# A change to a kernel

A Trainium2 kernel in raw Bass. Each change is traced through the code before it is run; then its result is given, and at the end why.

## The inputs

From the reference program:

~~~python
D_MODEL = 2048
BATCH = 1
SEQ = 256
DEPTH = 1
HEAD_DIM = 128
N_HEADS_TOTAL = D_MODEL // HEAD_DIM
N_HEADS_A = N_HEADS_TOTAL // 2
N_HEADS_B = N_HEADS_TOTAL - N_HEADS_A
DIFF_QK_DIM = HEAD_DIM // 2
WIDTH_A = N_HEADS_A * HEAD_DIM
WIDTH_B = N_HEADS_B * HEAD_DIM
MIX_WIDTH = WIDTH_A + WIDTH_B
IN_PROJ_WIDTH = 3 * WIDTH_A + 3 * WIDTH_B
DILATED_PATTERNS = ((128, 1), (512, 4), (2048, 16))
D_FF = -(-8 * D_MODEL // (3 * 256)) * 256
ROPE_THETA = 10000.0
RMS_EPS = 1e-6
Q_BLOCK = 128
CHUNK = 64
ROPE_THETA_2 = 500000.0
N_MEM = 256
EPS = 1e-6
MLA_HEADS = 8
MLA_NOPE = 128
MLA_ROPE = 64
MLA_V = 128
MLA_Q_LORA = 512
MLA_KV_LORA = 256
DSA_HEADS = 8
DSA_HEAD_DIM = 128
DSA_ROT = DSA_HEAD_DIM // 4
IDX_HEADS = 16
IDX_DIM = 64
IDX_ROT = IDX_DIM // 4
TOPK_MAX = 256
X_HEADS = 4
X_HEAD_DIM = 128
D_FF_2 = 4 * D_MODEL
MIX_WIDTH_2 = MLA_HEADS * MLA_V + DSA_HEADS * DSA_HEAD_DIM
D_IN = int(sum(IN_SPLITS))
_drawn_inputs = setup_inputs
def setup_inputs(seed=0):
    out = dict(first_inputs(seed))
    for name, value in second_inputs(seed + 1).items():
        if name != "x":
            out[name + "_2"] = value
    return out
def setup_inputs(seed=0):
    import zlib
    import numpy as np
    out = dict(_drawn_inputs(seed))
    spreads = {}
    factors = {'g_out_a': 2.715,
     'lambda_q1': 2.81,
     'lambda_k1': 8.0,
     'lambda_q2': 8.0,
     'g_subln_b': 3.432,
     'g_mix_2': 2.994,
     'g_cq_2': 8.0,
     'g_ckv_2': 8.0,
     'g_cross_2': 8.0,
     'g_mem_2': 8.0,
     'g_mlp_2': 9.739,
     'g_final_2': 7.868}
    for name, (base, spread) in spreads.items():
        noise = np.random.default_rng([zlib.crc32(name.encode()), seed]).standard_normal(out[name].shape)
        drawn = base * np.exp(spread * noise) if base else spread * noise
        out[name] = __import__('jax').numpy.asarray(drawn.astype(out[name].dtype))
    for name, factor in factors.items():
        out[name] = (out[name] * factor).astype(out[name].dtype)
    return out
~~~

## The kernel

This version passes the check below. Parts that the changes do not touch are left out, as marked.

~~~python
import numpy as np
import concourse.bass as bass
from concourse import mybir
F32 = mybir.dt.float32
F32R = mybir.dt.float32r
I32 = mybir.dt.int32
ALU = mybir.AluOpType
ACT = mybir.ActivationFunctionType
AX = mybir.AxisListType.X
P = 128
S = 256
MT = S // P
D = 2048
KD = D // P
DFF1, DFF2 = 5632, 8192
IN1, IN2 = 6144, 5008
BANK = 512
RAW, SPLIT = 8, 4
TILE = 1024
# ... lines 20 to 25 left out
KB = 1024
# ... lines 27 to 36 left out
O_CQ, O_CKV, O_KR, O_QD, O_KD, O_VD, O_QI, O_KI, O_WI = 0, 512, 768, 832, 1856, 2880, 3904, 4928, 4992
# ... lines 38 to 54 left out
    def __init__(self, sem, step=1):
        self.sem, self.step, self.n, self.values, self.counted = sem, step, 0, {}, False
    def next(self, *name):
        self.n += self.step
        self.values[name] = self.n
        return self.sem, self.step
    def at(self, *name):
        return self.sem, self.values[name] if self.counted else 1
# ... lines 63 to 69 left out
def build(nc, a, out):
# ... lines 71 to 73 left out
    for name, size in (("raw", 32 * KB), ("whi", 16 * KB), ("wlo", 16 * KB), ("x", 16 * KB), ("h", 32 * KB),
                       ("big", 64 * KB), ("acc", 16 * KB), ("rope", 8 * KB), ("mem", 8 * KB), ("small", 7 * KB + 256)):
        plan[name] = (at_, size)
        at_ += size
    def sb(name, region, off, shape, dt=F32):
        start, size = plan[region]
        n = 4 * int(np.prod(shape))
        assert off + n <= size, (name, off, n, size)
        return nc.alloc_sbuf_tensor_at(name, [P] + list(shape), dt, offset=start + off)
    raw = [sb(f"raw{r}", "raw", 4 * KB * r, [TILE]) for r in range(RAW)]
    whi = [sb(f"whi{r}", "whi", 4 * KB * r, [TILE], F32R) for r in range(SPLIT)]
    wlo = [sb(f"wlo{r}", "wlo", 4 * KB * r, [TILE], F32R) for r in range(SPLIT)]
    x = sb("x_res", "x", 0, [MT, D])
    h_both = sb("h_both", "h", 0, [2, KD, S], F32R)
    h_hi, h_lo = h_both[:, 0, :, :], h_both[:, 1, :, :]
    acc = [sb(f"ada_acc{i}", "acc", 8 * KB * i, [D]) for i in range(2)]
    kxT = sb("cross_kT", "mem", 0, [4, S])
    vx = sb("cross_v", "mem", 4 * KB, [MT, 512])
# ... lines 92 to 128 left out
    hid2 = sb("hidden2_T", "big", 0, [DFF2 // P, S])
    sg1 = sb("silu_gate", "big", 58 * KB, [MT, BANK])
    up_lo = [sb(f"up_low_part{i}", "acc", 8 * KB * i, [4, S]) for i in range(2)]
    up_sum = [sb(f"up_sum{i}", "acc", 8 * KB * i + 4 * KB, [4, S]) for i in range(2)]
    row_root = sb("root_in_all_rows", "mem", 0, [S])
    root_diag = sb("root_diagonals", "mem", KB, [MT, P])
    ones_up = sb("ones_for_root", "mem", 2 * KB, [P])
    src_hi = [sb(f"src_hi{i}", "rope", KB * i, [S], F32R) for i in range(4)]
    src_lo = [sb(f"src_lo{i}", "rope", 4 * KB + KB * i, [S], F32R) for i in range(4)]
# ... lines 138 to 144 stand in the diff
    ang = sb("angles", "h", 3 * KB, [MT, NROT])
    rnd = sb("turns", "h", 5 * KB, [MT, NROT])
    angr = sb("reduced", "h", 7 * KB, [2, MT, NROT])
    lamv = sb("lambda_rows", "h", 10 * KB, [4, 64])
    sil_t = sb("silu_tmp", "h", 11 * KB, [KD])
    post_tmp = [sb(f"post_tmp{m}", "big", (24 + 8 * m) * KB, [D]) for m in range(MT)]
    half_junks = [sb(f"half_junk{m}", "h", (24 + 4 * m) * KB, [TILE]) for m in range(MT)]
# ... lines 152 to 174 left out
    KM = [mla_k0[:, :, :], pj[:, :, O_QD + 512:O_QD + 1024]]
    VM = [mla_v0[:, :, :], pj[:, :, O_KD + 512:O_KD + 1024]]
    QM = [pj[:, :, O_VD:O_VD + 512], pj[:, :, O_VD + 512:O_VD + 1024]]
# ... lines 178 to 188 left out
    ps = nc.alloc_psum_tensor("ps", [P, 8, BANK], F32)
    def r32(ap):
        return ap.bitcast(F32)
    weights = []
    def col_tiles(w, nk, c0, width=BANK):
        n0 = len(weights)
        for j in range(nk // 2):
            rows = w[2 * j * P:(2 * j + 2) * P, c0:c0 + width]
            weights.append((rows.rearrange("(k p) n -> p k n", p=P), width))
        return n0
    def row_tiles(w, *orders):
        n0 = len(weights)
        for half, order in enumerate(orders):
            for kt in order:
                weights.append((w[kt * P:(kt + 1) * P, half * TILE:(half + 1) * TILE], 0))
        return n0
# ... lines 205 to 224 left out
    def slot_2(kind, i, w, nk, c0, width=BANK):
# ... lines 226 to 247 left out
    slot2_at = {n0 - BEAT2: x for x, (_, _, n0, _, _) in enumerate(SLOTS2)}
    slot2_of = {n - BEAT2: x for x, (_, _, n0, nk, _) in enumerate(SLOTS2) for n in range(n0, n0 + nk // 2)}
    IN2_X = {i: x for x, (kind, i, _, _, _) in enumerate(SLOTS2) if kind == "in2"}
    QB_X = {i: x for x, (kind, i, _, _, _) in enumerate(SLOTS2) if kind == "qb"}
    QX_ORDER = [(0, 0), (0, 1), (1, 0), (0, 2), (0, 3), (1, 1), (1, 2), (1, 3)]
    N_QX = len(weights)
    for half, j in QX_ORDER:
# ... lines 255 to 262 stand in the diff
    ACC_OF = (0, None, 1, 1, 0, 1)
    ada_at = {n: [] for n in range(N_END)}
    ADA_FIRST = [0, 1, 2, 3, 4, 5]
    for i in range(6, 64):
        ada_at[(i - 6) // 2].append(i)
# ... lines 268 to 274 left out
    IN_LAST = (4, 12, 20, 28)
# ... lines 276 to 288 left out
    BANKS = {"attn": ((0, 2), (4, 6)), "ffn": ((0, 6), (2, 4)), "mix": ((0, 2), (4, 6)), "cross": ((0, 2), (4, 6)), "mlp": ((0, 4), (2, 6))}
# ... lines 290 to 296 left out
    w_fetch, ada_fetch = {}, {}
    def fetch_weight(n):
        w_fetch[n] = len(fetches)
# ... lines 300 to 302 left out
        fetches.append(("ada", i))
    for i in ADA_FIRST[:4]:
        fetch_ada(i)
    fetch_weight(0)
    for i in ADA_FIRST[4:]:
# ... lines 308 to 317 stand in the diff
        return signals[-1]
    s_raw = [signal(f"s_raw{r}", 16) for r in range(RAW)]
    s_parc, s_park, s_parl, s_par, s_parg, s_mem, s_x, s_gfin, s_out = (signal(n, 16) for n in ("s_par_c", "s_par_k", "s_par_l", "s_par", "s_par_g", "s_mem", "s_x", "s_gfin", "s_out"))
    s_hi, s_lo, s_mm, s_ada = (signal(n) for n in ("s_hi", "s_lo", "s_mm", "s_ada"))
    s_srch, s_srcl = signal("s_src_hi"), signal("s_src_lo")
    s_v, s_a, s_g = signal("s_vector_own"), signal("s_scalar_own"), signal("s_pool_own")
    s_vec2, s_half, s_one, s_ones, s_ct, s_c, s_colt, s_cols, s_sile, s_sil1, s_lam, s_lame, s_ang, s_trig = (
        signal(n) for n in ("s_vec2_zeroed", "s_minus_half", "s_one", "s_ones", "s_c_transposed", "s_c", "s_cols_transposed", "s_cols", "s_silu_exp", "s_silu",
                            "s_lambda_sums", "s_lambda_exp", "s_angles", "s_trig"))
# ... lines 327 to 334 left out
        signal(n) for n in ("s_qk_transposed", "s_qk_copied", "s_scores", "s_maxima", "s_exps", "s_weights", "s_p_transposed",
                            "s_p_copied", "s_pv", "s_out_vector", "s_out_scalar"))
# ... lines 337 to 339 left out
    s_y, s_yf, s_xa, s_half0 = signal("s_rows_done"), signal("s_rows_read"), signal("s_x_added"), signal("s_first_half_read")
    s_ge, s_gm, s_um, s_hidt, s_hide = (signal(n) for n in ("s_gate_exp", "s_gate_product", "s_up_product", "s_hidden_transposed", "s_hidden_copied"))
    s_upr, s_ups, s_uph = signal("s_up_low_part"), signal("s_up_sum"), signal("s_up_squared")
    s_rdg, s_rsp, s_rrow = signal("s_root_diagonals"), signal("s_root_spread"), signal("s_root_rows")
    s_twv, s_twt, s_twc = signal("s_keys_twice"), signal("s_keys_transposed"), signal("s_keys_copied")
    s_qit, s_qie, s_ixs, s_ixr, s_ixv = (signal(n) for n in ("s_idx_q_transposed", "s_idx_q_copied", "s_idx_scores", "s_idx_relu", "s_idx_summed"))
    s_ltv, s_ltt, s_lth, s_ltl = (signal(n) for n in ("s_latents", "s_latents_transposed", "s_latents_hi", "s_latents_lo"))
# ... lines 347 to 352 stand in the diff
    for g in range(4):
        QT, KT = (w[:, :].rearrange("p (u n) -> p u n", u=4) for w in work1[:2])
        qk = lambda base, g=g: [(mu * S + m * P, proj[:, m, base + 512 * mu + P * g:base + 512 * mu + P * (g + 1)]) for mu in range(2) for m in range(MT)]
        units.append(dict(
            name=f"B{g}", p=1, par=g % 2, diff=True, normed=True, nkts=(1, 2), scale=64 ** -0.5, buf=work1, q=qk(3072), k=qk(4096),
# ... lines 358 to 398 left out
    def mix2_parts(kt, n=1):
# ... lines 400 to 424 left out
    def sync_program(Y):
# ... lines 426 to 429 left out
        for f, (kind, i) in enumerate(fetches):
# ... lines 431 to 441 left out
            if kind == "w":
                src, width = weights[i]
                dst = raw[r][:, 0:2 * width].rearrange("p (k n) -> p k n", k=src.shape[1]) if width else raw[r][:, :]
                if i in w_also:
                    also, c0 = w_also[i]
                    Y.dma_start(dst[:, :, c0:width], also).then_inc(*s_raw[r].next(f))
                    dst = dst[:, :, 0:c0]
            elif i < 64:
                _, c, kt = ADA[i]
                src = a["w_ada"][0][kt * P:(kt + 1) * P, 0:2 * D].rearrange("p (t n) -> p t n", t=2)[:, :, c * BANK:(c + 1) * BANK]
                dst = raw[r][:, :].rearrange("p (t n) -> p t n", t=2)
            else:
                part, kt, half = ADA[i]
# ... lines 455 to 461 left out
        for b in range(2):
            for c in range(2):
                Y.wait_ge(*(s_fin.at(1, 1, b) if c else s_fina.at(1, b)))
                c0 = c * TILE + b * BANK
                Y.dma_start(out[0, P:S, c0:c0 + BANK], x[:, 1, c0:c0 + BANK]).then_inc(*s_out.next(1, c, b))
        Y.wait_ge(*s_out.now())
    def pool_program(G):
# ... lines 469 to 487 left out
        def rows(name, slot):
            for m in range(MT):
                G.wait_ge(*s_sqs.at(name, m))
                root(slot + m, 1, 1.0 / D, name, m)
        rows("x", 0)
        rows("mem", 2)
        def own(ins):
            ins.then_inc(*s_g.next())
            G.wait_ge(*s_g.now())
# ... lines 497 to 527 left out
        G.wait_ge(*s_sqs.at("final", 1, 0))
        G.wait_ge(*s_sqs.at("final", 1, 1, 0))
        own(G.tensor_tensor(sq[:, s0:s0 + 1], sq[:, s0:s0 + 1], sq[:, s0 + 2:s0 + 3], ALU.add))
        G.wait_ge(*s_sqs.at("final", 1, 1, 1))
        own(G.tensor_tensor(sq[:, s0:s0 + 1], sq[:, s0:s0 + 1], sq[:, LAST_SLOT:LAST_SLOT + 1], ALU.add))
        root(s0, 1, 1.0 / D, "final", 1)
    def tensor_program(T):
# ... lines 535 to 538 left out
        def products(dst, ah, al, bh, bl, first, last):
            T.matmul(dst, ah, bh, start=first, stop=False)
            T.matmul(dst, al, bh, start=False, stop=False)
            return T.matmul(dst, ah, bl, start=False, stop=last)
        def col_tile(n, j, nk, b0, hi, lo, between=None):
            width = weights[n][1]
            T.wait_ge(*s_lo.at(n))
            wh, wl = whi[n % SPLIT], wlo[n % SPLIT]
            for kk in range(2):
                k, c = 2 * j + kk, slice(kk * width, (kk + 1) * width)
                for m in range(MT):
                    c_m = slice(m * P, (m + 1) * P)
                    ins = products(ps[:, b0 + m, 0:width], hi[:, k, c_m], lo[:, k, c_m], wh[:, c], wl[:, c], k == 0, k == nk - 1)
                    if kk == 1 and m == 1:
                        ins.then_inc(*s_mm.next(n))
                    if between:
                        between(2 * kk + m)
        def half_tile(name, n, half, hi, lo, ms, first, last, columns=(0, 1)):
            wh, wl = whi[n % SPLIT], wlo[n % SPLIT]
            for m in ms:
                for i in columns:
# ... lines 560 to 566 stand in the diff
                    ready(c)
                T.wait_ge(*s_lo.at(n0 + c))
                ins = half_tile(name, n0 + c, 1, *parts(c), (0,), c == nk, c == 2 * nk - 1)
            ins.then_inc(*s_y.next(name, 0))
# ... lines 571 to 589 stand in the diff
                ins = T.transpose(ps[:, b + k // 2, (k % 2) * S + m * P:(k % 2) * S + (m + 1) * P], x[:, m, (4 * g + k) * P:(4 * g + k + 1) * P], ident[:, :])
            ins.then_inc(*s_nt.next(i, g, m))
        def second_blocks(i, j):
            if j == 0:
                for m in range(MT):
                    T.wait_ge(*s_xa.at(i - 1, m, 1))
# ... lines 596 to 599 left out
        def ada_sums(part, bank, quarters=(0, 1, 2, 3)):
            for q in quarters:
                if q == 0:
                    T.wait_ge(*s_ada.at(PART_AT[part] + 31))
                for k in range(4 * q, 4 * q + 4):
                    ins = T.matmul(ps[:, bank, k:k + 1], acc[ACC_OF[part]][:, k * P:(k + 1) * P], one[:, :], start=True, stop=True)
                if q == 3:
                    ins.then_inc(*s_adat.next(part))
# ... lines 608 to 647 left out
        def unit_p(u):
            sc = u["buf"][2:]
            n_out, step = (2, 2) if u["diff"] else (4, 1)
            for t in range(MT):
                nk = u["nkts"][t] * P
                T.wait_ge(*s_pr.at(u["name"], t))
                for kt in range(u["nkts"][t]):
                    for i in range(n_out):
                        c0 = i * step * nk + kt * P
# ... lines 657 to 669 left out
        def unit_pv_turned(u):
            b0 = 4 * u["p"]
            for t in range(MT):
                T.wait_ge(*s_pe.at(u["name"], t))
                pT = u["buf"][1 - t][:, :].rearrange("p (k n) -> p k n", k=2)
                for i in range(4):
                    c0 = (i % 2) * S + t * P
# ... lines 677 to 722 left out
        for n in range(40):
            between = None
            if n - 2 in IN_LAST:
                between = lambda q, c=IN_LAST.index(n - 2): q > 1 and ada_block_sums(c, q - 2)
            if n - 3 in IN_LAST:
                between = lambda q, c=IN_LAST.index(n - 3): q < 2 and ada_block_sums(c, q + 2)
# ... lines 729 to 807 left out
        def ffn_sums(half, quarters=range(4)):
# ... lines 809 to 817 left out
        def ffn_transposes(m, pairs):
            for j in pairs:
                for k in range(2):
                    for r in (range(MT) if m == "both" else (m,)):
                        c0 = k * S + r * P if m == "both" else k * P
                        ins = T.transpose(ps[:, FFN_BANKS[m][j], c0:c0 + P], norm_x[r][:, (2 * j + k) * P:(2 * j + k + 1) * P], ident[:, :])
                ins.then_inc(*s_nt.next(H_FFN, m, j))
        def ffn_first(j, m):
# ... lines 826 to 828 left out
            wh, wl = whi[n % SPLIT], wlo[n % SPLIT]
# ... lines 830 to 911 left out
        def latents(kind):
            bank, blocks = (4, (4, 5)) if kind == "kv" else (4, range(4))
# ... lines 914 to 966 left out
        for t in range(-24, N_WO2 - BEAT2):
            kind, i, n0, nk, _ = SLOTS2[slot2_of[t]]
# ... lines 969 to 1001 left out
        def quad_tile(n, half, j, between):
            T.wait_ge(*s_lo.at(n))
            wh, wl = whi[n % SPLIT], wlo[n % SPLIT]
# ... lines 1005 to 1036 left out
        def ox_tile(c):
            T.wait_ge(*s_lo.at(N_OX + c))
            half_tile("cross", N_OX + c, 0, *ox_parts(c), range(MT), c == 0, c == 3).then_inc(*s_mm.next(N_OX + c))
        for q, (half, j) in enumerate(QX_ORDER):
# ... lines 1041 to 1054 left out
        T.wait_ge(*s_lo.at(N_OX + 1))
# ... lines 1056 to 1058 left out
        half_tile("cross", N_OX + 1, 0, *ox_parts(1), (1,), False, False).then_inc(*s_mm.next(N_OX + 1))
# ... lines 1060 to 1062 left out
        def first_blocks():
            for m in range(MT):
                T.wait_ge(*s_xa.at(3, m, 0))
# ... lines 1066 to 1069 left out
        def up_tile(n, j, banks):
            T.wait_ge(*s_lo.at(n))
            wh, wl = whi[n % SPLIT], wlo[n % SPLIT]
# ... lines 1073 to 1077 left out
            ins.then_inc(*s_mm.next(n))
        for i in range(DFF2 // BANK):
            for j in range(8):
                if i == 0:
                    T.wait_ge(*s_hl.at(H_UP, max(j, 1)))
                    if j == 0:
                        T.wait_ge(*s_xa.at(3, 0, 1))
# ... lines 1085 to 1087 left out
                elif j == 0:
                    T.wait_ge(*s_ups.at(i - 2))
                up_tile(N_UP2[i] + j, j, UP_BANKS[i % 2])
                if i == 0:
                    second_blocks(H_UP, j)
                if i == 0 and j == 7:
                    T.wait_ge(*s_hl.at(H_UP, 7))
# ... lines 1095 to 1113 stand in the diff
        def post(b0, dst, width, *name):
            A.activation(dst, ps[:, b0:b0 + 2, 0:width], ACT.Copy).then_inc(*s_post.next(*name))
        def h_group(i, g, pairs, gain, shift, xT=None, halves=(0, 1)):
            for n in halves:
                k = 4 * g + 2 * n
                if n == 0 and xT is None:
# ... lines 1120 to 1144 left out
        def ffn_square(m, c):
            A.wait_ge(*s_xa.at(0, m, c))
            square(x_half(m, c), (0, 6)[c] + m, norm_x[m][:, c * TILE:(c + 1) * TILE], "ffn", m, c)
        def ffn_scaled(m):
            A.wait_ge(*s_rsq.at("ffn", m))
            A.activation(norm_x[m][:, TILE:], x[:, m, TILE:], ACT.Copy, scale=sq2[:, m:m + 1]).then_inc(*s_nxa.next(H_FFN, m))
        def source(name, c, n0, srcT):
            if c >= 4:
                A.wait_ge(*s_mm.at(n0 + c - 4))
            A.activation(src_hi[c % 4][:, :], srcT[:, c % (srcT.shape[1]), :], ACT.Copy).then_inc(*s_srch.next(name, c))
        def x_square(i, name, m, c, junk):
            A.wait_ge(*s_xa.at(i, m, c))
            A.wait_ge(*s_sqs.now())
            square(x_half(m, c), X_SLOT[name] + 2 * c + m, junk, name, m, c)
        def y_square(name, m, c, n0, nk, junk):
            A.wait_ge(*(s_mm.at(n0 + nk - 1) if c == 0 else s_y.at(name, 0) if m == 0 else s_mm.at(n0 + 2 * nk - 1)))
# ... lines 1161 to 1167 left out
        def unit_step(u, step):
            name, b0 = u["name"], 4 * u["p"]
            QT, KT, sc0, sc1 = u["buf"]
            if step == 1:
                last = "r" if "qr" in u else "k" if u["k"] else "q"
                A.wait_ge(*s_qkt.at(name, "q"))
                A.activation(QT[:, :].rearrange("p (b n) -> p b n", b=2), ps[:, b0:b0 + 2, :], ACT.Copy).then_inc(*s_qke.next(name, "done" if last == "q" else "q"))
                if u["k"]:
                    A.wait_ge(*s_qkt.at(name, "k"))
                    A.activation(KT[:, :].rearrange("p (b n) -> p b n", b=2), ps[:, b0 + 2:b0 + 4, :], ACT.Copy).then_inc(*s_qke.next(name, "done" if last == "k" else "k"))
                if last == "r":
                    A.wait_ge(*s_qkt.at(name, "r"))
                    A.activation(qrT[:, :, :].rearrange("p j n -> p (j n)"), ps[:, b0, :], ACT.Copy).then_inc(*s_qke.next(name, "done"))
# ... lines 1181 to 1343 left out
        nk = DFF1 // P
# ... lines 1345 to 1360 left out
        def post_2(x):
            kind, i, _, _, width = SLOTS2[x]
# ... lines 1363 to 1370 left out
            else:
                g, c0 = i // 2, 2 * P * (i % 2)
                heads = ps[:, b0:b0 + 2, 0:width].rearrange("p m (h n) -> p m h n", h=2)
                first, second = (KM[g], VM[g]) if kind == "kvb" else (QM[g], None)
                A.activation(first[:, :, c0:c0 + 2 * P].rearrange("p m (h n) -> p m h n", h=2), heads[:, :, :, 0:P], ACT.Copy)
                second = second[:, :, c0:c0 + 2 * P].rearrange("p m (h n) -> p m h n", h=2) if kind == "kvb" else qr[:, :, 2 * i:2 * i + 2, :]
# ... lines 1377 to 1390 left out
        def latent_square(m, i):
            c0, w = ((O_CQ, 512), (O_CKV, 256))[i]
# ... lines 1393 to 1441 left out
        for c in range(29):
            ahead(min(N_WO2 + c + 3, N_WO2 + 31))
            if c == 0:
                A.wait_ge(*s_mm.at(N_WO2 - 1))
# ... lines 1446 to 1451 left out
        def cross_post(u):
            A.wait_ge(*s_mm.at(N_QX + (4, 7)[u["g"]]))
            c0 = 2 * u["g"] * P
            scaled_post(6 * u["g"], qx[:, :, c0:c0 + 2 * P], 2 * P, "cross", "qx", u["g"])
        def cross_q(u):
            A.wait_ge(*s_qkt.at(u["name"], "q"))
            A.activation(u["qT"][:, 0:2 * S], ps[:, u["bank"], :], ACT.Copy).then_inc(*s_qke.next(u["name"], "done"))
# ... lines 1459 to 1464 left out
        def cross_p(u, t):
            A.wait_ge(*s_pt.at(u["name"], t))
            A.activation(u["pT"][t][:, 0:4 * P], ps[:, u["bank"] + t, :], ACT.Copy).then_inc(*s_pe.next(u["name"], t))
        def cross_o(u):
            A.wait_ge(*s_o.at(u["name"], 1))
            A.activation(ox_hi[:, 2 * u["g"]:2 * u["g"] + 2, :].rearrange("p k n -> p (k n)"), ps[:, u["bank"], :], ACT.Copy).then_inc(*s_oxh.next(u["g"]))
# ... lines 1471 to 1502 left out
        def up_low(i):
            A.wait_ge(*s_mm.at(N_UP2[i] + 7))
            if i > 1:
                A.wait_ge(*s_ups.at(i - 2))
            for a in range(2):
                ins = A.activation(up_lo[i % 2][:, 2 * a:2 * a + 2, :], up_half(i, a, S), ACT.Copy)
            ins.then_inc(*s_upr.next(i))
# ... lines 1510 to 1515 stand in the diff
                if i == 0 and j in (1, 2):
                    h_group(H_UP, 1 + j, X_BANKS[H_UP], g_mlp, None)
                if i == 0 and j in (3, 4):
# ... lines 1519 to 1525 stand in the diff
                        A.activation(row_root[:, :], ps[:, 2, 0:S], ACT.Copy).then_inc(*s_rrow.next())
                    up_low(i - 1)
# ... lines 1528 to 1545 stand in the diff
        A.wait_ge(*s_fin.at("xg", 0))
        A.activation(x_half(0, 0), xg[:, 0, :], ACT.Copy, scale=root(0)).then_inc(*s_fina.next(0))
        for b in range(2):
            A.wait_ge(*s_xa.at(4, 1, 1, b))
            A.wait_ge(*s_sqs.now())
            square(last_piece(b)[0], (X_SLOT["final"] + 3, LAST_SLOT)[b], out_junk[1][:, 0:BANK], "final", 1, 1, b)
        A.wait_ge(*s_rsq.at("final", 1))
        A.wait_ge(*s_fin.at("xg", 1))
        for b in range(2):
            c_b = slice(b * BANK, (b + 1) * BANK)
            A.activation(x[:, 1, c_b], xg[:, 1, c_b], ACT.Copy, scale=root(1)).then_inc(*s_fina.next(1, b))
# ... lines 1557 to 1566 stand in the diff
            V.wait_ge(*s_raw[f % RAW].at(f))
            dst = acc[ACC_OF[part]][:, half * TILE:(half + 1) * TILE]
            src, c = raw[f % RAW][:, :], sil[:, kt:kt + 1]
            if kt == 0:
                V.wait_ge(*(s_adat.at("in", 3) if part in (2, 4) else s_adat.at(2) if part == 3 else s_adat.at("ffn", 1)))
                V.tensor_scalar(dst, src, c, None, ALU.mult).then_inc(*s_ada.next(i))
            else:
                V.wait_ge(*s_ada.at(i - 2))
                V.scalar_tensor_tensor(dst, src, c, dst, ALU.mult, ALU.add).then_inc(*s_ada.next(i))
        def ada_block(i):
            _, c, kt = ADA[i]
            f = ada_fetch[i]
            V.wait_ge(*s_raw[f % RAW].at(f))
# ... lines 1580 to 1584 left out
            else:
                V.wait_ge(*s_ada.at(i - 2))
                V.scalar_tensor_tensor(dst, src, w, dst, ALU.mult, ALU.add).then_inc(*s_ada.next(i))
# ... lines 1588 to 1594 left out
        def first_gain(c):
            V.wait_ge(*s_adat.at("in", c))
            bank, k = 6 + c % 2, 4 * c
            V.tensor_tensor(mod[:, k:k + 4], ps[:, bank, 0:4], cols[:, C_BADA + k:C_BADA + k + 4], ALU.add)
            own(V.tensor_tensor(mod[:, 16 + k:20 + k], ps[:, bank, 4:8], cols[:, C_BADA + 16 + k:C_BADA + 20 + k], ALU.add))
            V.scalar_tensor_tensor(gsc[:, k:k + 4], mod[:, 16 + k:20 + k], 1.0, cols[:, C_GPRE + k:C_GPRE + k + 4], ALU.add, ALU.mult).then_inc(*s_gsc.next("in", c))
            V.wait_ge(*s_gsc.at("in", c))
        def own(ins):
            ins.then_inc(*s_v.next())
            V.wait_ge(*s_v.now())
        def modulation(part, bank):
            V.wait_ge(*s_adat.at(part))
            V.tensor_tensor(mod[:, part * 16:part * 16 + 16], ps[:, bank, 0:KD], cols[:, C_BADA + part * 16:C_BADA + part * 16 + 16], ALU.add).then_inc(*s_mod.next(part))
        def gate_diagonal(part, gcol, step):
            if step == 0:
                V.wait_ge(*s_mod.at(part))
                own(V.tensor_tensor(gsc[:, :], mod[:, part * 16:part * 16 + 16], cols[:, gcol:gcol + 16], ALU.mult))
            else:
                V.tensor_tensor(diag[part][:, :, :], ident[:, :].unsqueeze(1).to_broadcast([P, KD, P]),
                                gsc[:, :].unsqueeze(2).to_broadcast([P, KD, P]), ALU.mult).then_inc(*s_diag.next(part))
# ... lines 1615 to 1650 left out
        def source(name, c, srcT):
            V.wait_ge(*s_srch.at(name, c))
            V.tensor_tensor(src_lo[c % 4][:, :], srcT[:, c % (srcT.shape[1]), :], r32(src_hi[c % 4][:, :]), ALU.subtract).then_inc(*s_srcl.next(name, c))
        def x_add(i, name, m, c, n0, nk):
            V.wait_ge(*(s_mm.at(n0 + nk - 1) if c == 0 else s_y.at(name, 0) if m == 0 else s_mm.at(n0 + 2 * nk - 1)))
            V.tensor_tensor(in_banks(x_half(m, c)), in_banks(x_half(m, c)), y_half(name, m, c), ALU.add).then_inc(*s_xa.next(i, m, c))
# ... lines 1657 to 1661 left out
        def gate_rest(i, name, m, first, between=None):
# ... lines 1663 to 1906 left out
        nk = DFF1 // P
# ... lines 1908 to 1940 left out
        def latents(i, kind):
            for m in range(MT):
                c0, w = ((O_CQ, 512), (O_CKV, 256))[i]
# ... lines 1944 to 1959 left out
        def mla_rope(g, m):
            if m == 0:
                V.wait_ge(*s_post.at("b2", QB_X[2 * g + 1]))
            part = qr[:, m, 4 * g:4 * g + 4, :]
# ... lines 1964 to 2031 left out
            own(V.tensor_copy(sc, ps[:, u["bank"] + t, :]))
            own(V.tensor_reduce(c, sc.rearrange("p (u n) -> p u n", u=2), AX, ALU.max))
            V.tensor_scalar(c, c, -u["scale"], None, ALU.mult).then_inc(*s_ng.next(u["name"], t))
        def cross_sums(u, t):
# ... lines 2036 to 2039 left out
            V.tensor_tensor(sc, sc, r.unsqueeze(2).to_broadcast([P, 2, S]), ALU.mult).then_inc(*s_pr.next(u["name"], t))
        def cross_o(u):
            V.wait_ge(*s_oxh.at(u["g"]))
            hi, lo = (part[:, 2 * u["g"]:2 * u["g"] + 2, :].rearrange("p k n -> p (k n)") for part in (ox_hi, ox_lo))
            V.tensor_tensor(lo, ps[:, u["bank"], :], r32(hi), ALU.subtract).then_inc(*s_oxl.next(u["g"]))
# ... lines 2045 to 2071 left out
        def up_sums(i):
# ... lines 2073 to 2078 left out
            ins.then_inc(*s_ups.next(i))
        def up_positive(i):
            u = up_sum[i % 2]
            V.wait_ge(*s_rrow.at())
            V.wait_ge(*s_ups.at(i))
            V.scalar_tensor_tensor(u[:, :, :], u[:, :, :], 0.0, row_root[:, :].unsqueeze(1).to_broadcast([P, 4, S]), ALU.max, ALU.mult).then_inc(*s_uph.next(i))
        for i in range(DFF2 // BANK):
            for j in range(8):
                low(N_UP2[i] + j + ((1, 1, 2, 2, 2, 2, 2, 2)[j] if i == 0 else 2))
# ... lines 2088 to 2094 stand in the diff
                        V.wait_ge(*s_rsq.at("mlp", m))
                        ins = V.tensor_scalar(root_diag[:, m, :], ident[:, :], sq2[:, X_SLOT["mlp"] + m:X_SLOT["mlp"] + m + 1], None, ALU.mult)
                    ins.then_inc(*s_rdg.next())
                if i and j == 1:
                    up_sums(i - 1)
                if i and j == 2:
# ... lines 2101 to 2119 stand in the diff
            cols_b, bank = last_piece(b)
            V.wait_ge(*(s_mm.at(N_END - 1) if b else s_y.at("mlp", 1)))
            V.tensor_tensor(cols_b, cols_b, bank, ALU.add).then_inc(*s_xa.next(4, 1, 1, b))
        V.wait_ge(*s_rsq.at("final", 1))
        for b in range(2):
            cols_b, _ = last_piece(b)
            V.scalar_tensor_tensor(cols_b, cols_b, root(1), g_row[:, TILE + b * BANK:TILE + (b + 1) * BANK], ALU.mult, ALU.mult).then_inc(*s_fin.next(1, 1, b))
# ... lines 2127 to 2155 left out
~~~

## The check

Each version is built for the chip and then run in the instruction-level simulator with its race detector on. The run must end, and the outputs must be finite and agree with the reference within bounds. A version can fail by a data race, a semaphore race, a deadlock, NaN or inf, wrong values, a read of memory that it has not written, or a refusal by the build. The simulator fills memory that was never written with NaN and refuses most reads of bytes that still belong to an earlier tile.

## Change 1, to the kernel above

~~~diff
--- before.py
+++ after.py
@@ -138,7 +138,10 @@
     gated = sb("gated_first_half", "acc", 0, [MT, TILE])
     x_junk = [sb(f"x_junk{m}", "big", (24 + 4 * m) * KB, [TILE]) for m in range(MT)]
     out_junk = [sb(f"out_junk{m}", "acc", (8 + 4 * m) * KB, [TILE]) for m in range(MT)]
-    xg = sb("x_gained", "h", 0, [MT, TILE])
+    xg = sb("x_gained", "mem", 0, [MT, TILE])
+    raw_blocks = sb("raw_blocks", "raw", 0, [RAW // 2, 4, BANK])
+    b_sum = sb("weight_block_sums", "mem", 0, [4, BANK])
+    a_sum = sb("row_block_sums", "h", 28 * KB, [4, P])
     vec1 = sb("vec_rows1", "h", 0 * KB, [P])
     vec2 = sb("vec_rows2", "h", 1 * KB, [P])
     inv = sb("inv_freq", "h", 2 * KB, [NROT])
@@ -255,8 +258,26 @@
         weights.append((a["w_q_cross_2"][0][4 * j * P:(4 * j + 4) * P, half * S:(half + 1) * S].rearrange("(k p) n -> p k n", p=P), BANK))
     N_OX = row_tiles(a["w_o_cross_2"][0], range(4), range(4))
     N_UP2 = [col_tiles(a["w_up_2"][0], KD, i * BANK) for i in range(DFF2 // BANK)]
-    N_D2 = row_tiles(a["w_down_2"][0], range(DFF2 // P), range(DFF2 // P))
+    N_D2 = len(weights)
+    SEVEN = (3, 7, 11, 15, 19, 23, 27)
+    D2 = []
+    for half in range(2):
+        for q in range(DFF2 // P // 2):
+            row_tiles(a["w_down_2"][0], *([[]] * half + [(2 * q, 2 * q + 1)]))
+            if q in SEVEN:
+                D2 += [(half, SEVEN.index(q), part) for part in range(4)]
+                weights += [(None, 0), (None, 0)]
+            else:
+                D2 += [(half, None, 2 * q), (half, None, 2 * q + 1)]
     N_END = len(weights)
+    D2_HALF, D2_ALL = [half for half, _, _ in D2].index(1), len(D2)
+    assert N_END == N_D2 + D2_ALL
+    D2_AT = {(half, s, part): i for i, (half, s, part) in enumerate(D2) if s is not None}
+    D2_SRC = [i for i, (_, s, part) in enumerate(D2) if s is None or part in (0, 3)]
+    SRC_SLOT = {i: k % 4 for k, i in enumerate(D2_SRC)}
+    SRC_WAS = {i: D2_SRC[k - 4] for k, i in enumerate(D2_SRC) if k >= 4}
+    a_hi = [sb(f"row_sums_hi{s}", "h", 4 * KB * s, [4, P], F32R) for s in range(len(SEVEN))]
+    a_lo = [sb(f"row_sums_lo{s}", "h", 4 * KB * s + 2 * KB, [4, P], F32R) for s in range(len(SEVEN))]
     ADA = [(None, c, kt) for c in range(4) for kt in range(KD)]
     ADA += [(part, kt, half) for part in range(2, 6) for kt in range(KD) for half in range(2)]
     PART_AT = {part: 32 * part for part in range(2, 6)}
@@ -308,10 +329,34 @@
         fetch_ada(i)
     fetch_weight(1)
     for n in range(N_END):
-        if n + 2 < N_END:
+        if n + 2 < N_END and weights[n + 2][0] is not None:
             fetch_weight(n + 2)
         for i in ada_at[n]:
             fetch_ada(i)
+    def pair_blocks(half, s):
+        r = w_fetch[N_D2 + D2_AT[half, s, 0]] % RAW
+        assert r % 2 == 0 and w_fetch[N_D2 + D2_AT[half, s, 1]] % RAW == r + 1
+        return raw_blocks[:, r // 2, :, :]
+    def weight_source(n):
+        half, s, part = D2[n - N_D2] if n >= N_D2 else (0, None, 0)
+        if s is None:
+            return raw[w_fetch[n] % RAW][:, 0:2 * weights[n][1] or TILE]
+        rb = pair_blocks(half, s)
+        return (rb[:, 0:4:2, :], rb[:, 3, :], b_sum[:, 0:2, :], b_sum[:, 2:4, :])[part]
+    def weight_part(ring, n):
+        t = ring[n % SPLIT]
+        if n >= N_D2 and D2[n - N_D2][1] is not None:
+            return t[:, 0:BANK] if D2[n - N_D2][2] == 1 else t[:, :].rearrange("p (b n) -> p b n", b=2)
+        return t[:, 0:2 * weights[n][1] or TILE]
+    def row_source(i):
+        _, s, part = D2[i]
+        if s is None:
+            return hid2[:, part, :], slice(0, S)
+        kt = 2 * SEVEN[s]
+        return (hid2[:, kt:kt + 2, 0:P], slice(0, S)) if part == 0 else (hid2[:, kt + 1, P:S], slice(0, P))
+    def row_part(ring, i):
+        part = ring[SRC_SLOT[i]][:, row_source(i)[1]]
+        return part.rearrange("p (k n) -> p k n", k=2) if D2[i][1] is not None and D2[i][2] == 0 else part
     signals = []
     def signal(name, step=1):
         signals.append(Signal(nc.alloc_semaphore(name), step))
@@ -347,6 +392,8 @@
     s_kept = signal("s_dsa_0_kept")
     s_oxh, s_oxl = signal("s_cross_o_hi"), signal("s_cross_o_lo")
     s_fin, s_fina = signal("s_final_rows"), signal("s_final_rows_a")
+    s_bsum, s_asum, s_ash, s_asl = signal("s_weight_sums"), signal("s_row_sums"), signal("s_row_sums_hi"), signal("s_row_sums_lo")
+    s_fixe, s_fix = signal("s_first_product_copied"), signal("s_products_read")
     def two(f):
         return [f(i, m) for i in range(4) for m in range(MT)]
     units = []
@@ -560,7 +607,7 @@
                     c, c_m = slice(i * BANK, (i + 1) * BANK), slice(m * P, (m + 1) * P)
                     ins = products(ps[:, BANKS[name][half][m] + i, :], hi[:, c_m], lo[:, c_m], wh[:, c], wl[:, c], first, last)
             return ins
-        def row_ends(name, n0, nk, parts, between=None, ready=None, in_pieces=False):
+        def row_ends(name, n0, nk, parts, between=None, ready=None):
             ends = range(2 * nk - 4, 2 * nk)
             for c in ends:
                 if ready:
@@ -571,19 +618,15 @@
             if between:
                 between()
             for c in ends:
-                if in_pieces and c == 2 * nk - 1:
-                    half_tile(name, n0 + c, 1, *parts(c), (1,), False, True, (0,)).then_inc(*s_y.next(name, 1))
-                    half_tile(name, n0 + c, 1, *parts(c), (1,), False, True, (1,)).then_inc(*s_mm.next(n0 + c))
-                else:
-                    half_tile(name, n0 + c, 1, *parts(c), (1,), c == nk, c == 2 * nk - 1).then_inc(*s_mm.next(n0 + c))
-        def ring_stage(name, n0, nk, hook, in_pieces=False):
+                half_tile(name, n0 + c, 1, *parts(c), (1,), c == nk, c == 2 * nk - 1).then_inc(*s_mm.next(n0 + c))
+        def ring_stage(name, n0, nk, hook):
             parts = lambda c: (src_hi[c % 4], src_lo[c % 4])
             for c in range(2 * nk - 4):
                 hook(c)
                 T.wait_ge(*s_srcl.at(name, c))
                 T.wait_ge(*s_lo.at(n0 + c))
                 half_tile(name, n0 + c, c // nk, *parts(c), range(MT), c % nk == 0, c % nk == nk - 1).then_inc(*s_mm.next(n0 + c))
-            row_ends(name, n0, nk, parts, None, lambda c: T.wait_ge(*s_srcl.at(name, c)), in_pieces)
+            row_ends(name, n0, nk, parts, None, lambda c: T.wait_ge(*s_srcl.at(name, c)))
         def x_transposes(i, g, m):
             b = X_BANKS[i][g][0]
             for k in range(4):
@@ -1095,19 +1138,68 @@
                     T.wait_ge(*s_rdg.at())
                     T.matmul(ps[:, 2, 0:S], ones_up[:, :], root_diag[:, :, :].rearrange("p m n -> p (m n)"), start=True, stop=True).then_inc(*s_rsp.next())
         T.wait_ge(*s_ups.at(14))
-        def last_hidden2(c):
-            if c == DFF2 // P:
-                T.wait_ge(*s_ups.at(15))
-        ring_stage("mlp", N_D2, DFF2 // P, last_hidden2, True)
+        def seven_products(i):
+            half, s, part = D2[i]
+            n = N_D2 + i
+            wh, wl = whi[n % SPLIT], wlo[n % SPLIT]
+            own_, other = BANKS["mlp"][half], BANKS["mlp"][1 - half]
+            if i in SRC_SLOT:
+                T.wait_ge(*s_srcl.at("mlp", i))
+                rows = lambda c: (src_hi[SRC_SLOT[i]][:, c * P:(c + 1) * P], src_lo[SRC_SLOT[i]][:, c * P:(c + 1) * P])
+            sums = lambda k: (a_hi[s][:, k, :], a_lo[s][:, k, :])
+            if part == 0:
+                if s == 0:
+                    if half == 0:
+                        T.wait_ge(*s_ups.at(15))
+                    else:
+                        for m in range(MT):
+                            T.wait_ge(*s_xa.at(4, m, 0))
+                todo = [(rows(0), 0, other[0], True), (rows(1), 1, own_[0], False)]
+            elif part == 1:
+                T.wait_ge(*s_asl.at(s))
+                todo = [(sums(3), 0, own_[0] + 1, False)]
+            elif part == 2:
+                todo = [(sums(1), 0, other[1] + 1, True), (sums(0), 1, other[1], True)]
+            else:
+                todo = [(sums(2), 0, other[0] + 1, True), (rows(0), 1, own_[1], False)]
+            T.wait_ge(*s_lo.at(n))
+            for (ah, al), b, bank, apart in todo:
+                c = slice(b * BANK, (b + 1) * BANK)
+                ins = products(ps[:, bank, :], ah, al, wh[:, c], wl[:, c], apart and s == 0, apart and s == len(SEVEN) - 1)
+            ins.then_inc(*s_mm.next(n))
+        d2_parts = lambda i: (src_hi[SRC_SLOT[i]], src_lo[SRC_SLOT[i]])
+        for i in range(D2_ALL - 4):
+            half, s, _ = D2[i]
+            n = N_D2 + i
+            if i == D2_HALF:
+                T.wait_ge(*s_fix.at(0))
+            if s is not None:
+                seven_products(i)
+                continue
+            T.wait_ge(*s_srcl.at("mlp", i))
+            T.wait_ge(*s_lo.at(n))
+            half_tile("mlp", n, half, *d2_parts(i), range(MT), i in (0, D2_HALF), i == D2_HALF - 1).then_inc(*s_mm.next(n))
+        for i in range(D2_ALL - 4, D2_ALL):
+            T.wait_ge(*s_srcl.at("mlp", i))
+            T.wait_ge(*s_lo.at(N_D2 + i))
+            ins = half_tile("mlp", N_D2 + i, 1, *d2_parts(i), (0,), False, i == D2_ALL - 1)
+        ins.then_inc(*s_y.next("mlp", 0))
+        for i in range(D2_ALL - 4, D2_ALL - 1):
+            half_tile("mlp", N_D2 + i, 1, *d2_parts(i), (1,), False, False).then_inc(*s_mm.next(N_D2 + i))
+        half_tile("mlp", N_END - 1, 1, *d2_parts(D2_ALL - 1), (1,), False, True, (0,)).then_inc(*s_y.next("mlp", 1))
+        half_tile("mlp", N_END - 1, 1, *d2_parts(D2_ALL - 1), (1,), False, True, (1,)).then_inc(*s_mm.next(N_END - 1))
     def scalar_program(A):
         def ahead(to, state=[0]):
             for n in range(state[0], min(to, N_END - 1) + 1):
-                f = w_fetch[n]
-                A.wait_ge(*s_raw[f % RAW].at(f))
+                half, s, part = D2[n - N_D2] if n >= N_D2 else (0, None, 0)
+                if s is not None and part > 1:
+                    A.wait_ge(*s_bsum.at(half, s))
+                else:
+                    for f in [w_fetch[n]] + ([w_fetch[n + 1]] if s is not None and part == 0 else []):
+                        A.wait_ge(*s_raw[f % RAW].at(f))
                 if n >= SPLIT:
                     A.wait_ge(*s_mm.at(n - SPLIT))
-                size = 2 * weights[n][1] or TILE
-                A.activation(whi[n % SPLIT][:, 0:size], raw[f % RAW][:, 0:size], ACT.Copy).then_inc(*s_hi.next(n))
+                A.activation(weight_part(whi, n), weight_source(n), ACT.Copy).then_inc(*s_hi.next(n))
             state[0] = max(state[0], to + 1)
         def square(src, slot, junk, *name):
             A.activation(junk, src, ACT.Square, accum_out=sq[:, slot:slot + 1]).then_inc(*s_sqs.next(*name))
@@ -1510,6 +1602,20 @@
         def hidden_square(i):
             A.wait_ge(*s_uph.at(i))
             A.activation(hid2[:, 4 * i:4 * i + 4, :], up_sum[i % 2][:, :, :], ACT.Square).then_inc(*s_hide.next(2, i))
+        def row_hi(i):
+            if i in SRC_SLOT:
+                if i in SRC_WAS:
+                    A.wait_ge(*s_mm.at(N_D2 + SRC_WAS[i]))
+                A.activation(row_part(src_hi, i), row_source(i)[0], ACT.Copy).then_inc(*s_srch.next("mlp", i))
+            half, s, part = D2[i]
+            if half == 0 and s is not None and part == 1:
+                A.wait_ge(*s_asum.at(s))
+                A.activation(a_hi[s][:, :, :], a_sum[:, :, :], ACT.Copy).then_inc(*s_ash.next(s))
+        def first_product(half):
+            last = N_D2 + D2_AT[half, len(SEVEN) - 1, 3]
+            A.wait_ge(*s_mm.at(last))
+            A.wait_ge(*s_lo.at(last))
+            A.activation(b_sum[:, 0, :], ps[:, BANKS["mlp"][1 - half][0], :], ACT.Copy).then_inc(*s_fixe.next(half))
         for i in range(DFF2 // BANK):
             for j in range(8):
                 ahead(N_UP2[i] + j + ((1, 1, 2, 2, 3, 3, 3, 3)[j] if i == 0 else 3))
@@ -1519,7 +1625,7 @@
                     x_square(3, "mlp", j - 3, 1, x_junk[j - 3][:, :])
                 if i == 15 and j > 5:
                     A.wait_ge(*s_hide.at(2, 14))
-                    source("mlp", j - 6, N_D2, hid2)
+                    row_hi(j - 6)
                 if i and j == 0:
                     if i == 1:
                         A.wait_ge(*s_rsp.at())
@@ -1528,18 +1634,20 @@
                 if i and j == 3:
                     hidden_square(i - 1)
         up_low(15)
-        nk = DFF2 // P
-        for c in range(2 * nk - 3):
-            if c + 2 < 2 * nk:
-                source("mlp", c + 2, N_D2, hid2)
+        for c in range(D2_ALL - 3):
+            if c + 2 < D2_ALL:
+                row_hi(c + 2)
             ahead(min(N_D2 + c + 3, N_END - 1))
+            for half in range(2):
+                if c == D2_AT[half, len(SEVEN) - 1, 3] + 1:
+                    first_product(half)
             if c == 3:
                 hidden_square(15)
                 A.wait_ge(*s_hide.at(2, 15))
                 A.dma_start(g_row[:, :], a["g_final_2"].rearrange("(o d) -> o d", o=1).to_broadcast([P, D])).then_inc(*s_gfin.next())
-            if c in (nk + 4, nk + 5):
-                x_square(4, "final", c - nk - 4, 0, out_junk[c - nk - 4][:, :])
-        source("mlp", 2 * nk - 1, N_D2, hid2)
+            if c in (D2_HALF + 4, D2_HALF + 5):
+                x_square(4, "final", c - D2_HALF - 4, 0, out_junk[c - D2_HALF - 4][:, :])
+        row_hi(D2_ALL - 1)
         root = lambda m: sq2[:, X_SLOT["final"] + m:X_SLOT["final"] + m + 1]
         x_square(4, "final", 0, 1, out_junk[0][:, :])
         A.wait_ge(*s_rsq.at("final", 0))
@@ -1557,10 +1665,49 @@
     def vector_program(V):
         def low(to, state=[0]):
             for n in range(state[0], min(to, N_END - 1) + 1):
-                size = 2 * weights[n][1] or TILE
+                half, s, part = D2[n - N_D2] if n >= N_D2 else (0, None, 0)
+                if s is not None and part == 0:
+                    weight_sums(half, s)
                 V.wait_ge(*s_hi.at(n))
-                V.tensor_tensor(wlo[n % SPLIT][:, 0:size], raw[w_fetch[n] % RAW][:, 0:size], r32(whi[n % SPLIT][:, 0:size]), ALU.subtract).then_inc(*s_lo.next(n))
+                V.tensor_tensor(weight_part(wlo, n), weight_source(n), r32(weight_part(whi, n)), ALU.subtract).then_inc(*s_lo.next(n))
             state[0] = max(state[0], to + 1)
+        def weight_sums(half, s):
+            rb = pair_blocks(half, s)
+            for part in range(2):
+                f = w_fetch[N_D2 + D2_AT[half, s, part]]
+                V.wait_ge(*s_raw[f % RAW].at(f))
+            own(V.tensor_tensor(b_sum[:, 0:2, :], rb[:, 0:4:3, :], rb[:, 1:2, :].to_broadcast([P, 2, BANK]), ALU.add))
+            own(V.tensor_tensor(b_sum[:, 2, :], b_sum[:, 0, :], rb[:, 3, :], ALU.add))
+            V.tensor_tensor(b_sum[:, 3, :], b_sum[:, 2, :], rb[:, 2, :], ALU.add).then_inc(*s_bsum.next(half, s))
+        def row_sums(s):
+            kt = 2 * SEVEN[s]
+            own(V.tensor_tensor(a_sum[:, 0:2, :], hid2[:, kt, :].rearrange("p (m n) -> p m n", m=2), hid2[:, kt:kt + 2, P:S], ALU.subtract))
+            own(V.tensor_tensor(a_sum[:, 2, :], a_sum[:, 1, :], hid2[:, kt, 0:P], ALU.subtract))
+            V.tensor_tensor(a_sum[:, 3, :], a_sum[:, 2, :], hid2[:, kt + 1, 0:P], ALU.add).then_inc(*s_asum.next(s))
+        def row_lo(i):
+            half, s, part = D2[i]
+            if half == 0 and s is not None and part == 0:
+                row_sums(s)
+            if i in SRC_SLOT:
+                V.wait_ge(*s_srch.at("mlp", i))
+                V.tensor_tensor(row_part(src_lo, i), row_source(i)[0], r32(row_part(src_hi, i)), ALU.subtract).then_inc(*s_srcl.next("mlp", i))
+            if half == 0 and s is not None and part == 1:
+                V.wait_ge(*s_ash.at(s))
+                V.tensor_tensor(a_lo[s][:, :, :], a_sum[:, :, :], r32(a_hi[s][:, :, :]), ALU.subtract).then_inc(*s_asl.next(s))
+        def products_added(half, step):
+            other = BANKS["mlp"][1 - half]
+            c0 = half * TILE
+            first, second = (x[:, :, c0 + b * BANK:c0 + (b + 1) * BANK] for b in range(2))
+            if step == 0:
+                V.wait_ge(*s_fixe.at(half))
+                own(V.tensor_tensor(b_sum[:, 1, :], ps[:, other[0] + 1, :], b_sum[:, 0, :], ALU.add))
+                own(V.tensor_tensor(b_sum[:, 2, :], ps[:, other[1], :], b_sum[:, 1, :], ALU.add))
+            elif step == 1:
+                own(V.tensor_tensor(second, second, ps[:, other[1] + 1:other[1] + 2, :].to_broadcast([P, MT, BANK]), ALU.add))
+                V.tensor_tensor(second, second, b_sum[:, 1:3, :], ALU.subtract).then_inc(*s_fix.next(half))
+            else:
+                V.wait_ge(*s_fix.at(half))
+                own(V.tensor_tensor(first, first, b_sum[:, 0:3:2, :], ALU.add))
         def ada(i):
             part, kt, half = ADA[i]
             f = ada_fetch[i]
@@ -2088,7 +2235,7 @@
                 if i == 0 and j in (1, 2):
                     h_group(H_UP, 1 + j, X_BANKS[H_UP], g_mlp, None)
                 if i == 15 and j > 5:
-                    source("mlp", j - 6, hid2)
+                    row_lo(j - 6)
                 if i == 0 and j == 5:
                     V.memset(ones_up[:, :], 1.0)
                     for m in range(MT):
@@ -2101,19 +2248,22 @@
                     up_positive(i - 1)
         up_sums(15)
         up_positive(15)
-        nk = DFF2 // P
-        for c in range(2 * nk - 2):
-            source("mlp", c + 2, hid2)
+        for c in range(D2_ALL - 2):
+            row_lo(c + 2)
             low(min(N_D2 + c + 2, N_END - 1))
-            if c in (nk + 1, nk + 2):
-                x_add(4, "mlp", c - nk - 1, 0, N_D2, nk)
-            if c in (nk + 6, nk + 7):
-                m = c - nk - 6
+            if c in (D2_HALF + 1, D2_HALF + 2):
+                x_add(4, "mlp", c - D2_HALF - 1, 0, N_D2, D2_HALF)
+            for half in range(2):
+                step = c - D2_AT[half, len(SEVEN) - 1, 3] - 2
+                if 0 <= step < 3:
+                    products_added(half, step)
+            if c in (D2_ALL - 5, D2_ALL - 4):
+                m = c - D2_ALL + 5
                 V.wait_ge(*s_gfin.at())
                 V.wait_ge(*s_sqs.at("final", m, 0))
                 V.tensor_tensor(xg[:, m, :], x_half(m, 0), g_row[:, 0:TILE], ALU.mult).then_inc(*s_fin.next("xg", m))
         root = lambda m: sq2[:, X_SLOT["final"] + m:X_SLOT["final"] + m + 1]
-        x_add(4, "mlp", 0, 1, N_D2, nk)
+        x_add(4, "mlp", 0, 1, N_D2, D2_HALF)
         V.wait_ge(*s_rsq.at("final", 0))
         V.scalar_tensor_tensor(x_half(0, 1), x_half(0, 1), root(0), g_row[:, TILE:], ALU.mult, ALU.mult).then_inc(*s_fin.next(0, 1))
         for b in range(2):
~~~

### Trace

**Step 1. The diff in order.**
- SBUF: `xg` moves from `h` 0 to `mem` 0 (8 KB). `raw_blocks` aliases all of `raw`. `b_sum` is 8 KB at `mem` 0, `a_sum` 2 KB at `h` 28 KB.
- Weights: `N_D2` tiles become a `D2` list. Seven pairs per half take four parts, two with `None` weights. `a_hi`/`a_lo` take `h` 0 to 28 KB.
- Fetch loop skips `None`. Helpers select sources and ring views.
- Six signals are added.
- Tensor: `row_ends`/`ring_stage` lose `in_pieces`; `seven_products` and its loop replace the mlp ring.
- Scalar: `ahead` handles parts; `row_hi` and `first_product` are added.
- Vector: `low`, `weight_sums`, `row_sums`, `row_lo` and `products_added`; the positions of `x_add` and `xg` change.

**Step 2. Indices.** Per half there are 25 plain pairs (50 entries) and 7×4 = 28, so `D2_HALF` = 78 and `D2_ALL` = 156. Part 0 of pair s is at 6+10s: 6, 36 (s=3), 66. The last part 3 is at 69, and at 147 in half 1. `row_tiles` adds two entries and `[(None, 0), (None, 0)]` two more, matching the four `D2` entries. Pairs q=30,31 are plain, so the last four tiles are plain too.

**Step 3. Is the algebra right?** Write A11, A12 for rows m=0 with kt, kt+1, and A21, A22 for m=1. `rb` holds B11, B12, B21, B22 in order.
- `b_sum`: b0=B11+B12, b1=B22+B12, b2=b0+B22, b3=b2+B21.
- `a_sum`: a0=A11−A21, a1=A21−A22, a2=a1−A11, a3=a2+A12.
- Part 0: P=A11·B11 to other[0], A12·B21 to own[0]. Part 1: a3·B22 to own[0]+1. Part 2: X=a1·b0 to other[1]+1, R=a0·b1 to other[1]. Part 3: Q=a2·b2 to other[0]+1, A22·b3 to own[1].

Expanding −P−Q+X+a3·B22: a2·(B22−b2) = −a2·b0, so −a2·b0+a1·b0 = A11·b0; minus P leaves A11·B12, and A12·B22 remains. That is C12. For C22, −P−Q−R+X: −Q+X = A11·b0−a2·B22, and minus P gives A11·B12−a2·B22. Subtracting R leaves A21·B12+A22·B22. C21 = P+Q+R+A22·b3 is the opposite combination for column 0: P+Q = a1·b0+a2·B22−A11·B12; adding R gives A21·B11−A22·(B11+B12+B22), and A22·b3 restores A22·B21. All four blocks hold.

`first_product` copies b_sum[0]=P, and `products_added` forms [1]=P+Q, [2]=P+Q+R. `second` gets +X and −`b_sum[:, 1:3, :]`; `first` gets +`b_sum[:, 0:3:2, :]`. The signs and rows match.

**Step 4. PSUM banks.** `BANKS["mlp"]` is ((0,4),(2,6)). Half 0 owns 0,1,4,5 and borrows 2,3,6,7. Can the borrow meet up-projection data? Entry 6 waits `s_ups.at(15)`, which used to precede use of 2,3,6,7; the wait moved with the use. Each borrowed bank has one group: start at s=0, stop at s=6. The Trainium skill's PSUM page says `first_mm` clears the bits of the whole bank in the written quadrants; no second group shares a bank, so nothing is lost. Own banks start at entries 0 and 78, before any part adds to them. Half 1 starts 2,3,6,7 after `T.wait_ge(*s_fix.at(0))`, and borrows 0,1,4,5 after both `s_xa.at(4, m, 0)`.

Reads: `first_product` waits `s_mm.at(last)`; Vector waits `s_fixe` before its own borrowed reads, each with `own` up to the step 1 subtract. No bank is touched by two engines at once.

**Step 5. Raw slots.** Is a slot refilled while its partner part reads it? Part 0's hi and lo read blocks 0 and 2, one in each slot. Slot r+1 belongs to part 1, whose lo follows both. Slot r's block 1 is read by the first `own` in `weight_sums`, before part 0's lo. The Sync wait at 431 to 441 is left out; if it is keyed on the occupant's `s_lo`, as suits the old ring, it covers all readers. The even-slot assertion needs an even fetch count before `N_D2`. The visible families (8 tiles per column block, pairs of 32, 192 ada fetches) are even; slot definitions are partly left out.

**Step 6. `b_sum` in `mem`.** `row_root` is last read in `up_positive(15)`; `weight_sums(0, 0)` comes at Vector c=4, after the `own` waits of `row_sums(0)`. `ones_up` and `root_diag` were consumed before `s_rrow`. Overwrite between pairs: `low` waits `s_hi` of part 3 before the next sums. Scalar writes `b_sum[:, 0, :]` after `s_lo.at(last)`, so part 2's readers are done. Vector's adds run at c=71,72,73, and the next sums at c=82. In half 1 they run at 149,150,151; `xg` m=0 is written at c=151 after step 2's `own`. The overlap closes in program order plus that wait.

**Step 7. `h` region.** The activations `h_both` fill it until the last up tile. `a_sum` is first written at c=4, after `up_sums(15)`, whose data comes through `up_low(15)` waiting on the last up matmul. `a_hi` follows `s_asum`. `g_row`'s address is left out; `acc` 0 to 8 KB is free at that time, but this cannot be read.

**Step 8. `hid2` reads by Vector.** `row_sums(0)` has no wait of its own. Earlier `row_lo` calls waited on `s_srch`, produced after Scalar's wait on `s_hide.at(2, 14)`. The largest kt+1 is 55, written by square 13. Blocks 60 to 63 are never summed. Ordered.

**Step 9. Source ring.** Slots go by source count mod 4, and `SRC_WAS` waits that slot's last matmul. Entry 73 waits entry 69. First four unchanged. `src_lo` follows `s_srch`.

**Step 10. Deadlock?** Around part 0 = 6: Vector c=4 does `row_sums`, `srcl(6)`, then `weight_sums`, needing hi(6) from Scalar c=3. Scalar c=5 needs `s_asum` and, for hi(8), `s_bsum`, both from Vector c=4. Vector c=5 needs `s_ash` from Scalar c=5. Middle: Scalar c=70 waits matmul 69, needing lo(69) from Vector c=67; Vector c=71 waits `s_fixe`, and hi(73) was issued before `first_product`. Tensor 78 waits `s_fix` from Vector c=72, needing hi(74), gated by matmul 70. Tensor 84 waits `x_add` at c=79,80, needing hi(82), gated by matmul 78. End: Scalar c=148, Vector 149 to 151, all inside ranges 153 and 154. No cycle.

**Step 11. Operands and same-engine hazards.** Vector instructions have at most one PSUM tensor each, legal by the skill's PSUM page. Dependent Vector operations are separated by `own` or a cross-engine wait, as the VectorE page's read-after-write warning requires; `b_sum[3]` is reread only after `s_hi`, which followed `s_bsum`. Split outputs are F32R views. The final x additions precede the squares: half 0 at c≤73 before `x_add` at 79, half 1 before the last `x_add`.

**Step 12. Weighing.** No fault was found in algebra, banks, rings or order. The riskiest new access is the borrowed banks being restarted in half 1, closed by `T.wait_ge(*s_fix.at(0))`. What remains is unseen: the Sync refill wait, fetch parity and the address of `g_row`. The forecast is a pass.

Verdict before the run: it passes the check (chance of passing: 85 in 100).

### Result

The version read memory that it had not written, or went out of bounds.

~~~text
RuntimeError: Attempt to read data for sbuf tensor raw_blocks_132 (id: 89) accessed memory that's potentially conflicting with
  - raw2_51 (line 82, 
~~~

## Trying a fix

The message, cut after `raw2_51 (line 82,`, names a read through `raw_blocks` of bytes still belonging to `raw2`; line 82 is the allocation in `sb`. Every fetch writes through `raw[r]`, but `raw_blocks = sb("raw_blocks", "raw", 0, ...)` allocates a second tensor over those bytes and nothing writes through it. Scalar's part 0 copy of `rb[:, 0:4:2, :]` at entry 6 is ordered before Vector's sums, so it is likely the refused read. Both raw semaphores had been waited for; ownership fails, not timing. A repair must give the writes and block reads one tensor. Making both names views of one allocation does this for `weight_source` and `weight_sums` together. The other new tensors, `b_sum`, `a_sum`, `a_hi` and `a_lo`, are written and read through their own names.

~~~diff
--- before.py
+++ after.py
@@ -81,5 +81,6 @@
         assert off + n <= size, (name, off, n, size)
         return nc.alloc_sbuf_tensor_at(name, [P] + list(shape), dt, offset=start + off)
-    raw = [sb(f"raw{r}", "raw", 4 * KB * r, [TILE]) for r in range(RAW)]
+    raw_all = sb("raw_all", "raw", 0, [RAW * TILE])
+    raw = [raw_all[:, r * TILE:(r + 1) * TILE] for r in range(RAW)]
     whi = [sb(f"whi{r}", "whi", 4 * KB * r, [TILE], F32R) for r in range(SPLIT)]
     wlo = [sb(f"wlo{r}", "wlo", 4 * KB * r, [TILE], F32R) for r in range(SPLIT)]
@@ -140,5 +141,5 @@
     out_junk = [sb(f"out_junk{m}", "acc", (8 + 4 * m) * KB, [TILE]) for m in range(MT)]
     xg = sb("x_gained", "mem", 0, [MT, TILE])
-    raw_blocks = sb("raw_blocks", "raw", 0, [RAW // 2, 4, BANK])
+    raw_blocks = raw_all[:, :].rearrange("p (r b n) -> p r b n", r=RAW // 2, b=4)
     b_sum = sb("weight_block_sums", "mem", 0, [4, BANK])
     a_sum = sb("row_block_sums", "h", 28 * KB, [4, P])
~~~

`raw_all` takes 8 × 1024 × 4 bytes, exactly the 32 KB of the region, and every address stays the same. Fetches and block reads now share an owner, so this refusal should go. The printed uses slice `raw[r]`, which a view allows as `h_hi` shows; a left-out use needing a tensor handle would break the build. The unseen refill wait, the address of `g_row` and the numerics of the seven products were hidden by the early stop. A pass is likely. Chance of passing: 80 in 100.

The patched version passed the check.

The run confirms that one shared tensor removes the refusal; the patched version was not run on a chip. Addresses, instructions and waits are unchanged, so the patch only quiets the check, and the change is kept whole. "Every fetch writes through `raw[r]`" is partly a guess: the printed lines set `dst` to views of `raw[r]` for the weights and the first `ada` fetches, but the only fetch DMA printed is the one for `also`, and lines 455 to 461, which begin inside the branch for later `ada` fetches, are left out. The run did not single out the refused read.

## Why change 1 failed

The deciding rule is the check's own: most reads of bytes that still belong to an earlier tile are refused, whatever the address and the waits. Before the change, each weight tile was read under the same `raw[r]` name that its fetch had filled, so writer and reader shared a tensor.

A chip would read the DMA's bytes either way, so by the code only the checker objects.

The trace in hindsight. Step 5 fell short. It asked only whether a slot could be refilled during the read, and settled on timing and parity. It never asked under which tensor the bytes of `return raw_blocks[:, r // 2, :, :]` are written. Step 1 had already recorded that "`raw_blocks` aliases all of `raw`", and no later step took that up.

The assumption was that matching addresses plus an `s_raw` wait make the bytes readable, which the stated check does not grant.

Step 12 ranked the restarted PSUM banks as the riskiest new access and left this one out, so its forecast of a pass was wrong. The recounted numbers hold: entries 6, 36, 66, 69 and 147, and the expansion of the four blocks in step 3. The patched version keeps that arithmetic, those banks and that order unchanged.

To carry over. When a change adds a second tensor over bytes that are filled through other tensors, ask at each read under the new name whether any of its bytes still belong to the tensor that filled them; if so, this simulator refuses most such reads even where address and waits are right. Views of one tensor do not raise the question.
